# A change to a kernel

A Trainium2 kernel in Tile. Each change is traced through the code before it is run; then its result is given, and at the end why.

## The inputs

From the reference program:

~~~python
D_MODEL = 1024
BATCH = 1
SEQ = 1024
DEPTH = 1
DEC_BATCH = 8
DEC_SEQ = 4
PAST_LEN = 8192
PAGE_SIZE = 128
GDN_HEADS = 4
GDN_DK = 128
GDN_DV = 128
MLSTM_HEADS = 4
MLSTM_DQK = 64
MLSTM_DV = 64
SSD_HEADS = 4
SSD_HEAD_DIM = 64
SSD_GROUPS = 2
SSD_STATE = 128
CONV_WIDTH = 4
FFN_CONV_WIDTH = 3
D_FF = 2816
CHUNK = 64
EPS = 1e-6
GDN_QK = GDN_HEADS * GDN_DK
GDN_V = GDN_HEADS * GDN_DV
MLSTM_QK = MLSTM_HEADS * MLSTM_DQK
MLSTM_V = MLSTM_HEADS * MLSTM_DV
SSD_INNER = SSD_HEADS * SSD_HEAD_DIM
SSD_BC = SSD_GROUPS * SSD_STATE
D_MIX = GDN_V + MLSTM_V + SSD_INNER
CONV_DIM = 2 * GDN_QK + GDN_V + SSD_INNER + 2 * SSD_BC
IN_COLS = CONV_DIM + GDN_V + 2 * GDN_HEADS + 2 * MLSTM_QK + 2 * MLSTM_V + 2 * MLSTM_HEADS + SSD_INNER + SSD_HEADS
CONV_SIZES = (GDN_QK, GDN_QK, GDN_V, SSD_INNER, SSD_BC, SSD_BC)
REST_SIZES = (GDN_V, GDN_HEADS, GDN_HEADS, MLSTM_QK, MLSTM_QK, MLSTM_V, MLSTM_V,
              MLSTM_HEADS, MLSTM_HEADS, SSD_INNER, SSD_HEADS)
~~~

The reference program's inputs, by name, type and shape:

~~~text
x_prompt: float32 [1, 1024, 1024]
x_sample: float32 [8, 4, 1024]
state_conv: float32 [1, 8, 3, 2304]
state_gdn: float32 [1, 8, 4, 128, 128]
state_mlstm_c: float32 [1, 8, 4, 64, 64]
state_mlstm_n: float32 [1, 8, 4, 64]
state_mlstm_m: float32 [1, 8, 4]
state_ssd: float32 [1, 8, 4, 64, 128]
state_ffn_conv: float32 [1, 8, 2, 2816]
norm_mix_pre: float32 [1, 1024]
norm_mix_post: float32 [1, 1024]
norm_ffn_pre: float32 [1, 1024]
norm_ffn_post: float32 [1, 1024]
w_in: float32 [1, 1024, 4116]
conv_w: float32 [1, 4, 2304]
conv_b: float32 [1, 2304]
gdn_a_log: float32 [1, 4]
gdn_dt_bias: float32 [1, 4]
gdn_norm: float32 [1, 128]
mlstm_i_bias: float32 [1, 4]
mlstm_f_bias: float32 [1, 4]
mlstm_norm: float32 [1, 64]
ssd_a_log: float32 [1, 4]
ssd_dt_bias: float32 [1, 4]
ssd_d: float32 [1, 4]
ssd_norm: float32 [1, 256]
w_out: float32 [1, 1024, 1024]
ffn_w_up: float32 [1, 1024, 5632]
ffn_conv_w: float32 [1, 3, 2816]
ffn_conv_b: float32 [1, 2816]
ffn_w_down: float32 [1, 2816, 1024]
~~~

## The kernel

This version passes the check below. Parts that the changes do not touch are left out, as marked.

~~~python
from contextlib import ExitStack, nullcontext
from itertools import chain
import concourse.bass as bass
import concourse.tile as tile
from concourse import mybir
from concourse._compat import with_exitstack
F32 = mybir.dt.float32
F32R = mybir.dt.float32r
AF = mybir.ActivationFunctionType
ALU = mybir.AluOpType
AX = mybir.AxisListType
PSUM = bass.MemoryType.PSUM
DRAM = bass.MemoryType.DRAM
P = 128
D = 1024
SEQ = 1024
DB = 8
DS = 4
NS = DB * DS
T = SEQ + NS
KD = D // P
KH = KD // 2
G = 352
NG = 3
Q = 264
NQ = 4
LASTP = SEQ - (NQ - 1) * Q
PLAIN = 4
AHEAD = 400
NCH = SEQ // P
DFF = 2816
NF = DFF // P
EPS = 1e-6
NEG = -1e30
PARTS = ((0, 1), (1, 6), (6, 10), (10, 14), (14, 18), (18, 22))
SEC = dict(gq=0, gk=512, gv=1024, sx=1536, sb=1792, sc=2048, gg=2304, ga=2816, gb=2820,
           mq=2824, mk=3080, mv=3336, mo=3592, mi=3848, mf=3852, sz=3856, sdt=4112)
UNITS = [("gdn", h, (("gk", h, 4 + h), ("gq", h, h), ("gv", h, 8 + h))) for h in range(4)]
UNITS += [("ssd", g, (("sb", g, 14 + g), ("sc", g, 16 + g), ("sx", g, 12 + g))) for g in range(2)]
UNITS += [("ml", p, (("mk", p, None), ("mq", p, None), ("mv", p, None))) for p in range(2)]
U_GDN, U_SSD, U_ML = 0, 4, 6
U_MIX = 2
GATES = [("gg", h) for h in range(4)] + [("mo", 0), ("mo", 1), ("sz", 0), ("sz", 1)]
FILL = [0, 2, 1, ("mo", 0), 3, 4, ("sz", 0), ("mo", 1), 5, ("sz", 1), 6, 7, ("gg", 0), ("gg", 1), ("gg", 2), ("gg", 3)]
TILE_ORDER = [(s, i) for _, _, ts in UNITS for s, i, _ in ts] + GATES
V_NPRE, V_NPOST, V_FPRE, V_FPOST = 0, 8, 16, 24
V_CW, V_CB = 32, 32 + 72
V_FW, V_FB = 122, 122 + 66
V_GN, V_MN, V_SN = 210, 211, 212
V_BIAS, V_ALOG, V_SGN = 214, 215, 216
V_D = 217
V_DC = 217 + 4
NV = V_DC + 1
FIRST = 1500
WAIT = dict(
    inv4=3140, blocks_in=7470, blocks_out=12000, inv=1760, out=3400, rows=3000, exp=690, gdn_unit=3720,
# ... lines 57 to 63 stand in the diff
FIN = 2
RSTD = [(1, 1), (1, 6), (2, 4)]
KS = (4, 5, 6, 7, 0, 1, 2, 3)
B16 = 16
LEVELS = (16, 32)
C_ID = 0
C_NEG = 128
C_LOW = 256
C_LV = C_LOW + 32
C_MH = C_LV + 128 * len(LEVELS)
C_MG = C_MH + 32
C_OB = C_MG + 16
NC_ = C_OB + P // B16
def constants():
    import numpy as np
    c = np.zeros((P, NC_ + 2 * P), np.float32)
    j, i = np.arange(P)[:, None], np.arange(P)[None, :]
    c[:, C_ID:C_ID + P] = np.eye(P)
    c[:, C_NEG:C_NEG + P] = np.where(j <= i, 0.0, NEG)
    c[:, NC_:NC_ + P] = np.where((j <= i) & (j // DS == i // DS), 0.0, NEG)
    c[:, NC_ + P:] = np.where(j < i, -1.0, 0.0)
    x = np.arange(2 * B16)[None, :]
    c[:, C_LOW:C_LOW + 2 * B16] = np.where((j % (2 * B16) // B16 == x // B16) & (j % B16 < x % B16), -1.0, 0.0)
    for n, s in enumerate(LEVELS):
        c[:, C_LV + P * n:C_LV + P * n + P] = ((j // s) % 2 == 1) & (j // (2 * s) == i // (2 * s)) & ((i // s) % 2 == 0)
    c[:, C_OB:C_OB + P // B16] = j // B16 == np.arange(P // B16)[None, :]
    b, h = (j % NS) // DS, j // NS
    x = np.arange(32)[None, :]
    c[:, C_MH:C_MH + 32] = (x // DB == h) & (x % DB == b)
    x = np.arange(16)[None, :]
    c[:, C_MG:C_MG + 16] = (x // DB == h // 2) & (x % DB == b)
    return c
class Weave:
    def __init__(self, before):
        self.before = before
        self.now = 0.0
        self.streams = []
    def add(self, gen, rank):
        self.streams.append([rank, gen, self.now, None])
        self.streams.sort(key=lambda s: s[0])
    def run(self, until):
        while not until():
            free = [s for s in self.streams if s[3] is None or s[3]()]
            s = next((s for s in free if s[2] <= self.now), None)
            if s is None:
                self.now = min(s[2] for s in free)
                continue
            s[3] = None
            try:
                with self.before() if s[0] < 8 else nullcontext():
                    v = next(s[1])
            except StopIteration:
                self.streams.remove(s)
                continue
            s[2] = self.now
            if callable(v):
                s[3] = v
            else:
                s[2] += v
def drain(gen):
    while True:
        try:
            next(gen)
        except StopIteration as e:
            return e.value
class Carve:
    def __init__(self, *parts):
        self.parts = [[p, 0] for p in parts]
    def tile(self, shape, dtype, name=None, bufs=None):
        n = 1
        for d in shape[1:]:
            n *= d
        for q in self.parts:
            p, at = q
            if at + n <= p.shape[1]:
                q[1] = at + n
                t = p[:, at:at + n]
                if len(shape) > 2:
                    names = " ".join("abcd"[:len(shape) - 1])
                    t = t.rearrange(f"p ({names}) -> p {names}",
                                    **{"abcd"[i]: shape[i + 1] for i in range(len(shape) - 1)})
                return t
        raise ValueError(name)
MIX = {("gg", h): h for h in range(4)} | {("mo", p): 4 + p for p in range(2)} | {("sz", g): 6 + g for g in range(2)}
def bc(ap, ax, n):
    a = ap.unsqueeze(ax)
    s = list(a.shape)
    s[ax] = n
    return a.to_broadcast(s)
@with_exitstack
def kernel_body(ctx: ExitStack, tc: tile.TileContext, I, O):
    nc = tc.nc
    weave = Weave(lambda: tc.high_priority(offset=FIRST))
    def mm(out, **kw):
        r = kw["rhs"]
        n = 1
        for d in r.shape[1:]:
            n *= d
        weave.now += max(n, 64) * (1 if r.dtype == F32R else 4) / 2.4
        return nc.tensor.matmul(out, **kw)
    def tr(out, in_, identity):
        weave.now += identity.shape[-1] * 2 / 2.4
        return nc.tensor.transpose(out, in_, identity)
    others = []
    def act(**kw):
        i = nc.scalar.activation(**kw)
        if kw["func"] in (AF.Exp, AF.Tanh, AF.Gelu_apprx_tanh):
            others.append(i)
        return i
    stt = nc.vector.scalar_tensor_tensor
    vtt = nc.vector.tensor_tensor
    vts = nc.vector.tensor_scalar
    gtt = nc.gpsimd.tensor_tensor
    gcopy = nc.gpsimd.tensor_copy
    dma = nc.sync.dma_start
    cst = ctx.enter_context(tc.tile_pool(name="cst", bufs=1))
    low, left, right = ExitStack(), ExitStack(), ExitStack()
    wp = ctx.enter_context(tc.tile_pool(name="wp", bufs=2))
    hnp = low.enter_context(tc.tile_pool(name="hnp", bufs=1))
    mxc = left.enter_context(tc.tile_pool(name="mxc", bufs=1))
    accp = ctx.enter_context(tc.tile_pool(name="accp", bufs=2, space=PSUM))
    sump = ctx.enter_context(tc.tile_pool(name="sump", bufs=1, space=PSUM))
    drp = ctx.enter_context(tc.tile_pool(name="drp", bufs=1, space=DRAM))
    vec = cst.tile([P, NV], F32, name="vec")
    con = mxc.tile([P, NC_], F32, name="con")
    cw2 = mxc.tile([P, 90], F32, name="cw2")
    conv_o = mxc.tile([P, 18, 27], F32, name="conv_o")
    st_conv = mxc.tile([P, 18, 24], F32, name="st_conv")
    ones = cst.tile([P, P], F32, name="ones")
    kons = cst.tile([P, 5], F32, name="kons")
    one1, half, mhalf, epsc = (kons[:, i:i + 1] for i in range(4))
    for ap, x in ((ones, 1.0), (one1, 1.0), (half, 0.5), (mhalf, -0.5), (epsc, EPS)):
        with tc.high_priority(offset=2 * FIRST):
            nc.gpsimd.memset(ap, x)
    ident = con[:, C_ID:C_ID + P]
    def col(v, p=P, p0=0):
        return vec[p0:p0 + p, v:v + 1]
    x1_dram = drp.tile([NQ, P, KD, Q], F32, name="x1_dram")
    hid_dram = drp.tile([NF, P, T], F32, name="hid_dram")
    rows_dram = drp.tile([16, SEQ], F32, name="rows_dram")
    samp_dram = drp.tile([9, 4, NS], F32, name="samp_dram")
    groups = [slice(g * G, (g + 1) * G) for g in range(NG)]
    quarters = [slice(q * Q, (q + 1) * Q) for q in range(NQ)]
    def load_w(src, kk, w=None, parts=None, cuts=1, tt=gtt):
        if w is None:
            w = wp.tile([P, kk, P], F32, name="w", bufs=3)
        wh, wl = parts or [wp.tile([P, kk, P], F32R, name=f"w{x}") for x in "hl"]
        for c in range(cuts):
            ks = slice(kk * c // cuts, kk * (c + 1) // cuts)
            dma(out=w[:, ks], in_=src[:, ks])
# ... lines 214 to 222 stand in the diff
            mm(ps[:, :n], lhsT=wh[:, k, :], rhs=xh, start=(k == ks[0]), stop=False)
            mm(ps[:, :n], lhsT=wh[:, k, :], rhs=xl, start=False, stop=False)
# ... lines 225 to 230 stand in the diff
    def halves():
        hw.extend(hnp.tile([P, T], F32R, name=f"h{i}") for i in range(2 * KD))
    rs = [None] * NG
    def new_rs(g):
        rs[g] = mxc.tile([P, G], F32, name=f"rs{g}")
        return rs[g]
    def scaled(out, ps, g, a, b):
        r = rs[g][:, a:b]
        if len(out.shape) == 3:
            ps, r = (t.rearrange("p (b t) -> p b t", t=DS) for t in (ps[:, a:b], r))
        else:
            ps = ps[:, a:b]
        vtt(out=out, in0=ps, in1=r, op=ALU.mult)
    def rstd_of(r, ssum, pool=sump, name="po"):
        n = ssum[0].shape[-1]
        ps = pool.tile([P, 512], F32, name=name)[:, :n]
        for s in ssum:
            mm(ps, lhsT=ones, rhs=s, start=(s is ssum[0]), stop=(s is ssum[-1]))
        r = ps if r is None else r
        log = nc.scalar.activation(out=r, in_=ps, func=AF.Ln, scale=1.0 / D, bias=epsc)
        in_order(log, tables[-1])
        nc.scalar.activation(out=r, in_=r, func=AF.Exp, scale=-0.5)
        return r
    def in_order(later, earlier):
        tc.add_manual_dep(later.ins, earlier.ins.name,
                          mybir.DependencyInfo(mybir.DependencyClass.NoSync, mybir.DependencyReason.DATA),
                          reason="order of the activation tables")
    tables = []
    def log_tables():
        t = nc.scalar.preload_act_table_set("natural_log_exp_and_others")
        for i in others:
            in_order(t, i)
        others.clear()
        tables.append(t)
    def split_scaled(x, k, vcol, g):
        xh, xl = hn_operand(k, g)
        act(out=xh, in_=x, func=AF.Copy, scale=col(vcol + k))
        stt(out=xl, in0=x, scalar=col(vcol + k), in1=xh.bitcast(F32), op0=ALU.mult, op1=ALU.subtract)
    def square_sum(pool, x, ss, k):
        sq = ss[k] if k < len(ss) else pool.tile(list(x.shape), F32, name="sq1", bufs=2)
        act(out=sq, in_=x, func=AF.Square)
        if k == KD - 1 and len(ss) > 1:
            vtt(out=ss[0], in0=ss[0], in1=ss[1], op=ALU.add)
        if k == KD - 1 or k >= len(ss):
            i = k % 2 if k < KD - 1 else 0
            (gtt if len(ss) > 1 and k % 2 == 0 else vtt)(out=ss[i % len(ss)], in0=ss[i % len(ss)], in1=sq, op=ALU.add)
    def sums(pool, name, n=2, w=G):
        return [pool.tile([P, w], F32, name=f"{name}{i}") for i in range(n)]
    order = ExitStack()
    order.enter_context(tc.manual_schedule(engines={mybir.EngineType.PE}))
    with tc.high_priority(offset=2 * FIRST):
        warm = sump.tile([P, 512], F32, name="po")
        for _ in range(WARM):
            nc.tensor.matmul(warm[:, :P], lhsT=ones, rhs=ones, start=True, stop=True)
    log_tables()
    with tc.high_priority(offset=2 * FIRST):
        dma(out=vec, in_=I["vec"])
    n1 = right.enter_context(tc.tile_pool(name="n1", bufs=1, side="right"))
    vts(out=cw2, in0=vec[:, V_CW:V_CW + 90], scalar1=0.5, scalar2=None, op0=ALU.mult)
    with ExitStack() as ph:
        mbp = ph.enter_context(tc.tile_pool(name="mbp", bufs=3, space=PSUM))
        mcp = ph.enter_context(tc.tile_pool(name="mcp", bufs=2, space=PSUM))
        nat = ph.enter_context(tc.tile_pool(name="nat", bufs=1))
        cvp = ph.enter_context(tc.tile_pool(name="cvp", bufs=2))
        unp = ph.enter_context(tc.tile_pool(name="unp", bufs=2))
        ngam = nat.tile([P, NCH, 8], F32, name="ngam")
        neg = nat.tile([P, NCH, 4], F32, name="neg")
        beta = nat.tile([P, NCH, 4], F32, name="beta")
        dtc = nat.tile([P, NCH, 4], F32, name="dtc")
        scol = nat.tile([P, NCH, 4], F32, name="scol")
        em = nat.tile([P, NCH, 4], F32, name="em")
        scl = nat.tile([P, 9], F32, name="scl")
        sneg = nat.tile([P, 8], F32, name="sneg")
        kqG = nat.tile([P, 2, P], F32, name="kqG")
        vG = nat.tile([P, P], F32, name="vG")
        kqM = nat.tile([P, 3, P], F32, name="kqM")
        kqS = nat.tile([P, 3, P], F32, name="kqS")
        nc.gpsimd.memset(kqM, 0.0)
        nc.gpsimd.memset(kqS[:, 2, :], 0.0)
        hgn = kons[:, 4:5]
        def sample_view(ap):
            return ap.rearrange("p (b t) -> p b t", t=DS)
        def tile_w(s, i):
            if (s, i) in early:
                return early.pop((s, i))
            return load_w(I["w_in"][TILE_ORDER.index((s, i))], KD)
        gated = {}
        def gate(s, i, m):
            w = tile_w(s, i)
            room = cvp.tile([P, 1083], F32, name="pre") if s != "mo" else None
# ... lines 321 to 327 stand in the diff
                    continue
                th = room[:, groups[(g + 1) % NG]]
                act(out=th, in_=x[:, a:b], func=AF.Tanh, scale=0.5)
                n = b
                if s == "gg":
                    n = min(max(512 * min(max(done["outs"] - 2 * i, 0), 2), a), b)
                    gated[i] = b
                    if n < b:
                        stt(out=mix[m][:, n:b], in0=th[:, n - a:], scalar=1.0, in1=x[:, n:b], op0=ALU.add, op1=ALU.mult)
                if n > a:
                    stt(out=x[:, a:n], in0=th[:, :n - a], scalar=1.0, in1=x[:, a:n], op0=ALU.add, op1=ALU.mult)
                    if s == "gg":
                        vtt(out=mix[m][:, a:n], in0=mix[m][:, a:n], in1=x[:, a:n], op=ALU.mult)
        LK = 1084
        def samp(ap):
            return ap[:, 1027:1083].rearrange("p (b s) -> p b s", s=7)[:, :, 0:DS]
        def samples_of(pre):
            return pre[:, 1027:1083].rearrange("p (b s) -> p b s", s=7)
        def conv_in(t, pre=None):
            if pre is None:
                pre = cvp.tile([P, 1083], F32, name="pre")
            nc.gpsimd.memset(pre[:, 0:3], 0.0)
            gcopy(out=samples_of(pre)[:, :, 0:3], in_=st_conv[:, t, :].rearrange("p (b s) -> p b s", s=3))
            return pre
        def conv_scaled(pre, ps, g):
            if g < 2:
                scaled(pre[:, 3 + g * G:3 + (g + 1) * G], ps, g, 0, G)
            else:
                scaled(pre[:, 3 + 2 * G:1027], ps, g, 0, 320)
                scaled(samples_of(pre)[:, :, 3:7], ps, g, 320, 352)
        def conv_tile(s, i, t, y):
            begun = early_pre.pop((s, i), None)
            pre = conv_in(t) if begun is None else begun
            if begun is None:
                w = tile_w(s, i)
# ... lines 363 to 369 stand in the diff
                a, b = g * G, (g + 1) * G if g < 2 else 1080
                act(out=y[:, a:b], in_=pre[:, a + 3:b + 3], func=AF.Identity, bias=cw2[:, 72 + t:73 + t],
                    scale=cw2[:, 4 * t + 3:4 * t + 4])
                for j in (2, 1, 0):
                    stt(out=y[:, a:b], in0=pre[:, a + j:b + j], scalar=cw2[:, 4 * t + j:4 * t + j + 1], in1=y[:, a:b],
                        op0=ALU.mult, op1=ALU.add)
                if g == 2:
                    gcopy(out=conv_o[:, t, 0:3], in_=pre[:, 1024:1027])
                    gcopy(out=conv_o[:, t, 3:27].rearrange("p (b s) -> p b s", s=3), in_=blk[:, :, 4:7])
                th = act(out=pre[:, a:b], in_=y[:, a:b], func=AF.Tanh)
                if begun is not None:
                    in_order(th, rows_ln[0])
                stt(out=y[:, a:b], in0=pre[:, a:b], scalar=1.0, in1=y[:, a:b], op0=ALU.add, op1=ALU.mult)
# ... lines 383 to 389 stand in the diff
                    scaled(y[:, 2 * G:SEQ], ps, g, 0, 320)
                    scaled(samp(y), ps, g, 320, 352)
        unit = {}
        live, have, at = set(), set(), {}
        done = dict(begun=0, gdn=0, outs=0, half=0, sub=0, pres=0, ml=0, mlp=0, ssdp=0)
        def settled(n, t):
            yield lambda: n in have
            yield max(0.0, at[n] + t - weave.now)
        def unit_tiles(u):
            kind, i, ts = UNITS[u]
            if u == U_MIX:
                kq, v = mkq, mv
            else:
                live.add(u)
                kq = unp.tile([P, 2, LK], F32, name="kq")
                v = unp.tile([P, LK], F32, name="v")
            unit[u] = kq, v
            def tile(n, s, ti, t):
                y = v if n == 2 else kq[:, n, :]
                if t is None:
                    yield from plain_tile(s, ti, y)
                else:
                    yield from conv_tile(s, ti, t, y)
                if kind == "gdn":
                    dst = vG if n == 2 else kqG[:, n, :]
                    gcopy(out=sample_view(dst[:, NS * i:NS * i + NS]), in_=samp(y))
                elif kind == "ssd" and n < 2:
                    for q in range(2):
                        h = 2 * i + q
                        gcopy(out=sample_view(kqS[:, n, NS * h:NS * h + NS]), in_=samp(y))
                else:
                    dst = kqM if kind == "ml" else kqS
                    for q in range(2):
                        h = 2 * i + q
                        gcopy(out=sample_view(dst[64 * q:64 * q + 64, n, NS * h:NS * h + NS]),
                              in_=samp(y[64 * q:64 * q + 64]))
                left.remove(n)
            left = [0, 1, 2]
            for n, (s, ti, t) in enumerate(ts):
                if (s, ti) in early_pre:
                    weave.add(tile(n, s, ti, t), 8)
                else:
                    yield from tile(n, s, ti, t)
            yield lambda: not left
        def fill():
            todo = [n for n in FILL if n not in have]
            while todo:
                def can(n):
                    if type(n) is int:
                        return (n == U_MIX and "rows" in have) or (n != U_MIX and len(live) < 2)
                    return "rows" in have and MIX[n] < 5 or done["gdn"] >= 2 * (U_MIX - U_GDN + 1)
                n = next((n for n in todo if can(n)), None)
                if n is None:
                    yield lambda: any(can(n) for n in todo)
                    continue
                todo.remove(n)
                if type(n) is tuple:
                    yield from gate(*n, MIX[n])
                else:
                    yield from unit_tiles(n)
                have.add(n)
                at[n] = weave.now
            have.add("all")
        early, early_pre, rows_ln = {}, {}, []
        def begin(rw):
            pres = [rw.tile([P, 1083], F32, name=x) for x in ("lf", "li")]
            sp = rw.tile([36, T], F32, name="rsp")
            raw = rw.tile([P, T], F32, name="raw")
            def tile_of(t):
                return t[:, :D].rearrange("p (k c) -> p k c", c=P)
            room = unp.tile([P, 2, LK], F32, name="kq")
            whole = [wp.tile([P, KD, P], F32, name="w", bufs=3), tile_of(room[:, 0, :]), tile_of(room[:, 1, :])]
            high = [wp.tile([P, KD, P], F32R, name="wh"), n1.tile([P, KD, P], F32R, name="wh1"),
                    tile_of(unp.tile([P, LK], F32R, name="v"))]
            low = [wp.tile([P, KD, P], F32R, name="wl")] + [n1.tile([P, KD, P], F32R, name=f"wl{i}") for i in (1, 2)]
            ws = list(zip(whole, high, low))
            srcs = [I["w_sm"]] + [I["w_in"][j] for j in range(2)]
            sums_x = []
            banks = [(accp, "acc")] * 2 + [(mbp, "mb")] * 3 + [(mcp, "mc")] * 2 + [(mbp, "mb"), (accp, "acc")]
            def finish(g, ps):
                with tc.high_priority(offset=FIRST):
                    scaled(raw[:, groups[g]], ps[0], g, 0, G)
# ... lines 472 to 478 left out
            for g in range(NG):
# ... lines 480 to 484 left out
                with tc.high_priority(offset=2 * FIRST) if g < 1 else nullcontext():
                    for k0, k1 in ([(0, 1), (1, 2)] if g < 1 else [(0, 2)]) + [(k, k + 2) for k in range(2, KD, 2)]:
                        x = n1.tile([P, 2, G], F32, name="xg", bufs=XB)
# ... lines 488 to 507 left out
                for k in range(KD):
                    xh, xl = hn_operand(k, g)
                    for (w, wh, wl), p in zip(ws, ps):
                        mm(p[:, :G], lhsT=wh[:, k, :], rhs=xh, start=(k == 0), stop=False)
                        mm(p[:, :G], lhsT=wh[:, k, :], rhs=xl, start=False, stop=False)
                        mm(p[:, :G], lhsT=wl[:, k, :], rhs=xh, start=False, stop=(k == KD - 1))
# ... lines 514 to 530 left out
        def small_rows(rw, raw, sp):
# ... lines 532 to 553 left out
            yield WAIT["rows1"]
# ... lines 555 to 606 left out
            yield WAIT["rows2"]
# ... lines 608 to 612 left out
            have.add("rows")
        def sample_rows():
            yield WAIT["rows3"]
# ... lines 616 to 780 left out
        pre, early_gdn = {}, {}
        def gdn_starts(gw):
            for j in range(8):
# ... lines 784 to 786 left out
                E = gw.tile([P, 4, P], F32, name="E", bufs=3)
                ef = E.rearrange("p u c -> p (u c)")
                dma(out=ef, in_=rows_dram[h, ts].partition_broadcast(P))
                yield WAIT["rows"]
# ... lines 791 to 812 left out
        def gdn_blocks(gw, j, kqs, v, E, egl, kw, NT, nk, tq, tmp):
            yield WAIT["kk"]
# ... lines 815 to 831 left out
        def gdn_scans(gw):
            for j in range(8):
# ... lines 834 to 837 left out
                for u in range(4):
# ... lines 839 to 841 left out
                    if u == 0:
                        kqs, egl, QT, kw, tq = pre.pop(j)
                        po = sump.tile([P, 512], F32, name="po").rearrange("p (u d) -> p u d", d=P)
# ... lines 845 to 847 left out
                    else:
# ... lines 849 to 853 left out
                        mm(po[:, u, :], lhsT=kqs[u][:, 1, :], rhs=S, start=True, stop=False)
# ... lines 855 to 868 left out
                    mm(po[:, u, :], lhsT=QT[:, u, :], rhs=P2, start=(S is None), stop=True)
# ... lines 870 to 873 left out
                ps = yield from gdn_out(gw, 4, po, tq)
# ... lines 875 to 955 left out
        def ml_scans(mw, Cb):
            for j in range(4):
# ... lines 958 to 963 left out
                for u in range(4):
# ... lines 965 to 967 left out
                    po = mcp.tile([P, 512], F32, name="mc")[:, :130]
                    for q in range(2):
                        mm(po, lhsT=E[:, q, u, :], rhs=va[:, u, q:q + 2, :], start=(q == 0), stop=(q == 1 and c == 0))
                    if c > 0:
                        mm(po, lhsT=kq[:, 1, tiles[u]], rhs=Cb, start=False, stop=True)
# ... lines 973 to 977 left out
                    num = po.rearrange("p (h d) -> p h d", h=2)
# ... lines 979 to 1002 left out
        def ssd_batch(sw, g, b, Ht, yss):
# ... lines 1004 to 1039 left out
            for u in range(4):
                ps = mbp.tile([P, 512], F32, name="mb")
                mm(ps[:, :P], lhsT=bn[:, u, :], rhs=xw[:, u].rearrange("p h d -> p (h d)"), start=True, stop=True)
                po = mcp.tile([P, 512], F32, name="mc")[:, :256].rearrange("p (h d) -> p h d", h=2)
                xdu = xd[:, u].rearrange("p h d -> p (h d)")
                for q in range(2):
                    mm(po[:, q], lhsT=E[:, q, u, :], rhs=xdu, start=True, stop=(Ht is None))
                    if Ht is not None:
                        mm(po[:, q], lhsT=eg[:, q, u * P:(u + 1) * P], rhs=Ht, start=False, stop=True)
# ... lines 1049 to 1057 left out
                for q in range(2):
                    dr = slice(64 * q, 64 * q + 64)
                    vtt(out=yss[:, u, 128 * g + 64 * q:128 * g + 64 * q + 64], in0=po[:, q, dr],
# ... lines 1061 to 1110 left out
        def sample_gdn(sw):
# ... lines 1112 to 1135 left out
            xs = sw.tile([P, 2, P], F32, name="xs")
            nc.scalar.copy(out=xs, in_=psx)
# ... lines 1138 to 1142 left out
            tr(ps[:, :P], xs[:, 0, :], ident)
# ... lines 1144 to 1154 left out
            mm(ps[:, :P], lhsT=xs[:, 1, :], rhs=ident, start=False, stop=True)
# ... lines 1156 to 1172 left out
            have.add("gdn samples")
        def sample_ml(sw, sx):
# ... lines 1175 to 1237 left out
            yield WAIT["s_norm"]
# ... lines 1239 to 1257 left out
            have.add("ml samples")
        def sample_ssd(sw):
            hs = [sw.tile([P, DB, P], F32, name="hs") for g in range(2)]
            xxs = cvp.tile([P, 1083], F32, name="pre")
# ... lines 1262 to 1319 left out
            have.add("ssd samples")
# ... lines 1321 to 1333 left out
        with tc.tile_pool(name="rw", bufs=1) as rw:
            weave.add(begin(rw), 8)
            weave.add(fill(), 9)
            weave.run(lambda: "rows" in have)
# ... lines 1338 to 1342 left out
        with tc.tile_pool(name="gw", bufs=1) as gw:
# ... lines 1344 to 1349 left out
        with tc.tile_pool(name="sw", bufs=1) as sw:
# ... lines 1351 to 1353 left out
        with tc.tile_pool(name="mw", bufs=1) as mw:
# ... lines 1355 to 1365 left out
        weave.run(lambda: "all" in have)
# ... lines 1367 to 1386 left out
        def product(m, w, q, pool):
            if m == 0:
                sqs[q] = on.tile([P, 2, Q], F32, name="ss", bufs=4)
            ps = yield from dense(pool, w, operand, KS, q, Q)
# ... lines 1391 to 1396 left out
        def finish(q):
            yield lambda: "left" in have if q == 1 else q == 0 or ("x", q - 1) in have
            xs = [new_pre()[:, :KH * Q].rearrange("p (k g) -> p k g", k=KH) if q == 1 else
                  on.tile([P, KH, Q], F32, name=f"x{i}") for i in range(2)]
            for i in range(2):
                dma(out=xs[i], in_=I["xQ"][q][:, KH * i:KH * i + KH])
            if q == 1:
                yield lambda: ("x", 0) in have
            yield WAIT["f_wait"]
# ... lines 1406 to 1409 left out
            for i in range(2):
# ... lines 1411 to 1413 left out
                vtt(out=xs[i], in0=xs[i], in1=m, op=ALU.add)
                dma(out=x1_dram[q, :, ks], in_=xs[i])
                if i == 0:
                    act(out=sx, in_=xs[i], func=AF.Square)
                    vtt(out=sx[:, 0:2], in0=sx[:, 0:2], in1=sx[:, 2:4], op=ALU.add)
                else:
                    for a in (0, 2):
                        act(out=sx[:, 2:4], in_=xs[i][:, a:a + 2], func=AF.Square)
                        vtt(out=s if a else sx[:, 0:2], in0=sx[:, 0:2], in1=sx[:, 2:4], op=ALU.add)
            for k in range(KD):
                act(out=mix[k][:, quarters[q]], in_=xs[k // KH][:, k % KH], func=AF.Copy, scale=col(V_FPRE + k))
            have.add(("x", q))
            yield WAIT["f_rows"][q]
            r = rstd_of(None, [s[:, 0, :], s[:, 1, :]], accp, "acc")
# ... lines 1428 to 1432 left out
            have.add(("normed", q))
        def tile_w(t):
            return t[:, :D].rearrange("p (k c) -> p k c", c=P)
        held = {}
        def hold(m, parts=None):
            held[m] = load_w(I["w_out"][m], KD, parts=parts, tt=vtt if m in (4, 7) else gtt)
        def project_first():
            for m in range(KD):
                with tc.high_priority(offset=300) if m == 1 else nullcontext():
                    w = load_w(I["w_out"][m], KD)
                for q in range(2):
                    yield from product(m, w, q, accp)
# ... lines 1445 to 1452 left out
            for m in range(4):
                yield from product(m, held[m], 2, accp)
            have.add("half")
        def project_last():
# ... lines 1457 to 1472 left out
            have.add("projected")
        onstack = ExitStack()
        on = onstack.enter_context(tc.tile_pool(name="on", bufs=1, side="right"))
        smp_done = lambda: all(x + " samples" in have for x in ("gdn", "ml", "ssd"))
        with tc.tile_pool(name="smp", bufs=1) as smp:
# ... lines 1478 to 1482 left out
            weave.run(lambda: "half" in have and smp_done())
# ... lines 1484 to 1486 left out
    with ExitStack() as ph:
# ... lines 1488 to 1492 left out
        have.add("left")
        def new_n(i, dtype=F32R):
            return fn.tile([P, T], dtype, name=f"n{i}") if i < 11 else hnp.tile([P, T], dtype, name="h12")
        def pieces(u, rooms):
# ... lines 1497 to 1502 left out
            for q in range(2 * u, 2 * u + 2):
                yield lambda: ("normed", q) in have
            vtt(out=B[0][0], in0=B[0][1], in1=B[0][0], op=ALU.subtract)
            yield WAIT["f_piece"] / 2
            vtt(out=B[0][1], in0=B[1][1], in1=B[0][1], op=ALU.subtract)
            yield WAIT["f_piece"] / 2
            vtt(out=B[1][1], in0=B[1][1], in1=B[0][0], op=ALU.subtract)
            split(6, B[1][1])
            yield WAIT["f_piece"]
            split(5, B[0][0])
            yield WAIT["f_piece"]
            split(7, B[0][1])
            yield WAIT["f_piece"]
            vtt(out=B[1][0], in0=B[1][0], in1=B[1][1], op=ALU.subtract)
            if u == 1:
                yield lambda: ("plain", 1) in have
# ... lines 1519 to 1523 left out
        def make_pieces():
            yield lambda: "projected" in have
            yield from pieces(0, {p: [(fn, f"n{2 * i + j}") for j in range(2)] for i, p in enumerate((6, 5, 7, 4))})
            for q in range(NQ):
                yield lambda: ("normed", q) in have
# ... lines 1529 to 1535 left out
            have.add("pieces")
# ... lines 1537 to 1634 left out
        class fast:
# ... lines 1636 to 1660 left out
            def run(self, p, u):
# ... lines 1662 to 1667 left out
                if first:
                    self.banks[u, b] = (accr if b else accp).tile([P, 512], F32, name="acc")[:, :Q]
# ... lines 1670 to 1693 left out
        def up():
            yield lambda: "projected" in have
            pres = [new_pre() for f in range(PLAIN)]
            for q in range(NQ):
                yield lambda: ("normed", q) in have
                for f in range(PLAIN):
                    ps = yield from dense(accr, held["up", f], operand, KD, q, Q)
                    gate_in(pres[f], q, None, ps)
                have.add(("plain", q))
            yield lambda: "pieces" in have
# ... lines 1704 to 1776 left out
        def down(m, w, q, qi, hid):
            nf = len(hid)
            ps = drain(dense(accr, w, lambda k, q: [t[:, quarters[q]] for t in hid[k]], nf, q, Q))
# ... lines 1780 to 1790 left out
        def final(q):
            x = fp.tile([P, KD, Q], F32, name="xf", bufs=2)
            dma(out=x, in_=x1_dram[q])
            r = rstd_of(None, ssum[q], accp, "acc")
# ... lines 1795 to 1839 left out
def pack(inputs):
# ... lines 1841 to 1844 left out
    w["xT"] = xt.T.reshape(KD, P, NG, G).transpose(2, 1, 0, 3)
# ... lines 1846 to 1924 left out
~~~

## The check

Each version is built for the chip and then run in the instruction-level simulator with its race detector on. The run must end, and the outputs must be finite and agree with the reference within bounds. A version can fail by a data race, a semaphore race, a deadlock, NaN or inf, wrong values, a read of memory that it has not written, or a refusal by the build. The simulator fills memory that was never written with NaN and refuses most reads of bytes that still belong to an earlier tile. Tile gives a tile its slot at its first write; tiles of one tag take their slots in the order in which the code first writes them, while other ready work may be reordered; a deadlock over slots is found when the kernel is built.

## Change 1, to the kernel above

~~~diff
--- before.py
+++ after.py
@@ -57,7 +57,7 @@
     norms=2680, kk=3700, scan1=460, scan2=1130, scan3=480, norm=6000, ml_unit=1120, ml_decay=1780, ml_kq=1330,
     ml_kw=1020, ml_scan=1070, ml_post=3000, gate=5000, ssd_x=1540, ssd_b=1170, ssd_decay=4000, ssd_scan=1020,
     ssd_unit=6650, ssd_post=2800, s_decay=3970, state=430, s_hop=2530, outer=760, s_ml=3230, s_out=2100,
-    s_norm=6310, rows1=9000, rows2=6960, rows3=8500, f_rows=(20000, 22000, 16000, 12500), f_wait=7000, f_piece=2600,
+    s_norm=6310, rows1=13500, rows2=6960, rows3=8500, f_rows=(20000, 22000, 16000, 12500), f_wait=7000, f_piece=2600,
 )
 WARM = 8
 XB = 4
@@ -214,9 +214,9 @@
             nc.scalar.copy(out=wh[:, ks], in_=w[:, ks])
             tt(out=wl[:, ks], in0=w[:, ks], in1=wh[:, ks].bitcast(F32), op=ALU.subtract)
         return wh, wl
-    def dense(pool, w, xs, kk, g, n=G):
+    def dense(pool, w, xs, kk, g, n=G, name="acc"):
         wh, wl = w
-        ps = pool.tile([P, 512], F32, name="acc")
+        ps = pool.tile([P, 512], F32, name=name)
         ks = range(kk) if type(kk) is int else kk
         for k in ks:
             xh, xl = xs(k, g)
@@ -225,6 +225,10 @@
             mm(ps[:, :n], lhsT=wl[:, k, :], rhs=xh, start=False, stop=(k == ks[-1]))
             yield 0
         return ps
+    turn = [0]
+    def mixer_dense(w, g):
+        turn[0] = (turn[0] + 1) % 3 if "rows" in have else 1
+        return dense(accp if turn[0] else sump, w, hn_operand, KD, g, name="acc" if turn[0] else "po")
     hw = []
     def hn_operand(k, g):
         return hw[k][:, groups[g]], hw[KD + k][:, groups[g]]
@@ -321,7 +325,7 @@
             x = room if s == "gg" else mix[m]
             for g in range(NG):
                 a, b = g * G, (g + 1) * G
-                ps = yield from dense(accp, w, hn_operand, KD, g)
+                ps = yield from mixer_dense(w, g)
                 scaled(x[:, a:b], ps, g, 0, G)
                 if s == "mo":
                     act(out=x[:, a:b], in_=x[:, a:b], func=AF.Tanh, scale=0.5)
@@ -363,7 +367,7 @@
             blk = samples_of(pre)
             for g in range(NG):
                 if begun is None:
-                    ps = yield from dense(accp, w, hn_operand, KD, g)
+                    ps = yield from mixer_dense(w, g)
                     conv_scaled(pre, ps, g)
                 else:
                     yield lambda: rows_ln
@@ -383,7 +387,7 @@
         def plain_tile(s, i, y):
             w = tile_w(s, i)
             for g in range(NG):
-                ps = yield from dense(accp, w, hn_operand, KD, g)
+                ps = yield from mixer_dense(w, g)
                 if g < 2:
                     scaled(y[:, g * G:(g + 1) * G], ps, g, 0, G)
                 else:
~~~

### Trace

1. The diff, hunk by hunk.
   - `rows1` goes from 9000 to 13500. It is a number that one generator, `small_rows`, yields to the weave.
   - `dense` gains `name="acc"` and uses it as the tag of its PSUM tile `[P, 512]` F32.
   - New `turn` and `mixer_dense`: before `"rows" in have` the turn is 1. Afterwards it cycles over 0, 1, 2. At 0 the tile comes from `sump` under tag `po`, otherwise from `accp` under tag `acc`.
   - `gate`, `conv_tile` and `plain_tile` call `mixer_dense(w, g)` in place of `dense(accp, ...)`.

2. `rows1`. `Weave.run` adds the number to `s[2]`, which only moves the point at which the stream is resumed. It creates no instruction. It shifts when `have.add("rows")` happens, and so when `turn` starts to cycle. No data ordering depends on it: the scans that read the rows are added only after `weave.run(lambda: "rows" in have)`, and Tile makes the semaphores from the traced order. This place closes.

3. The new `name` argument. The other callers (`product`, `up`, `down`) leave it out and get `acc`, as before. In `mixer_dense`, `hn_operand`, `have` and `sump` are looked up in the enclosing function. `hn_operand` is defined just below and `have` later in the same function body, both before any call from `fill`. Name resolution is sound.

4. Operand legality. The `po` tile is `[P, 512]` F32, 2048 bytes per partition, one bank, the same as `acc`. `dense` writes `ps[:, :352]`, 1408 bytes, inside the bank. `start=(k == ks[0])` is on the first of the 24 matmuls, so the written-bits are cleared by the group itself. Could stale bits of an earlier `po` tenant leak in? The Trainium skill's PSUM page says that the first matmul with that flag clears the bank's bits over the quadrants it writes; M is 128, so all four quadrants. `scaled` reads PSUM with one PSUM input on the vector engine, which is legal. No new bank is taken: `sump` already owns one for `po`.

5. Slots. `accp` has `bufs=2`, `sump` has `bufs=1`. Tag `po` therefore has one slot, and its users must follow one another whole. Who else uses it?
   - `warm`, at the head, finished long before.
   - `rstd_of` by default, `pool=sump, name="po"`.
   - `gdn_scans`: `po = sump.tile([P, 512], F32, name="po")` at `u == 0`.

   The last one matters, since it runs after `rows`, in the phase in which `turn` cycles.

6. How long does a scan hold `po`? It is created at `u == 0`, then written in each trip: `mm(po[:, u, :], lhsT=kqs[u][:, 1, :], rhs=S, start=True, stop=False)` and `mm(po[:, u, :], lhsT=QT[:, u, :], rhs=P2, start=(S is None), stop=True)` for u = 0, 1, 2, 3. Then `ps = yield from gdn_out(gw, 4, po, tq)` reads it. The lines that yield inside the u loop are left out. The table has `scan1=460, scan2=1130, scan3=480`, three waits named for this chain, which depends on itself through `S` and `P2`. The printed `yield from gdn_out` shows that this is a generator, advanced by the weave in pieces.

7. How long does the dense hold it? `dense` does `yield 0` after every k, eight times per group. Each k issues three matmuls of 352 columns, adding about 3 · 352 / 2.4 = 440 to `weave.now`, so a group spans about 3520. After each yield, `run` takes the lowest-ranked stream that is due. `fill` has rank 9 and goes behind any lower-ranked one.

8. First trips by hand. Before `rows`, `turn[0]` is 1, so every group uses `accp`. After `rows`: first call gives (1+1)%3 = 2, `accp`; second gives 0, `sump` with `po`; third gives 1; fourth 2; fifth 0 again. So one group in three goes to `po`. After `rows` the list `FILL` still holds many entries: unit 2 and `("mo", 0)` both require `"rows" in have`, and the later units wait on `len(live) < 2`, so they are projected while earlier GDN units are still being consumed. The `gg` gates even read `done["outs"]`, the progress of GDN outputs, while they run.

9. The question: can a dense on `po` and a scan on `po` overlap in issue order, and what then? `order.enter_context(tc.manual_schedule(engines={mybir.EngineType.PE}))` keeps the PE instructions in the order in which the code issues them; Tile may not reorder them to escape. Suppose the scan's trip u = 0 has been issued, the generator yields, and `fill` starts a group with turn 0. That group's first matmul is the first write of a new `po` tile, so it needs the single slot. The slot is released only after all accessors of the scan's `po`, among them the matmuls of u = 1, 2, 3. Those are issued later on PE, behind the blocked matmul. PE waits for a release that only PE's later instructions can bring: a cycle.

10. The reverse case. The dense has issued k = 0 to 3 into `po`, yields 0, and a due scan stream issues its u = 0 matmul into a new `po`. It waits for the dense tile's release, which needs k = 4 to 7 and the `scaled` read, all behind it on PE. A cycle again.

11. Does any line keep the two apart? `mixer_dense` tests only `"rows" in have`; it does not look at whether a scan holds `po`, and the printed lines of `gdn_scans` take `po` without asking about the dense. A half-unit scan of four trips costs about 4 · (460 + 1130 + 480) = 8280 by the table, eight such halves, against dense groups of about 3520 with one in three on `po`. Avoiding every overlap would need luck of timing over dozens of groups.

12. For contrast, `accp` with two slots has `fill` as its steady mixer user, with each group finished and then read in order, so it had no such nesting. The scans of the other kinds use `mcp` and `mbp`, so `po` had been left to the GDN chain in this phase. That points to the same finding.

13. Weighing. The operands, bank size, written-bits and names hold. The data flow is guarded by Tile, so a race or wrong values is not indicated. The remaining fault is one slot with two interleaved holders on an in-order PE; it is met when the kernel is built, before any run. The one doubt is the unseen yields inside the scan's u loop, though step 10 needs only the dense's own printed `yield 0`. The forecast is a slot deadlock found at build.

Verdict before the run: it deadlocks (chance of passing: 8 in 100).

### Result

The version deadlocked.

~~~text
DeadlockException: Deadlock detected!
Tile h8_6837 (needed by I-6895, InstDMACopy from kernel.py::1119) is waiting for a slot of tag 'h8' (without tag= or offset=, a tile's tag is its name) of pool 'hnp' (bufs=1); all of that tag's slots are held by h8_160.
Tile h9_6838 (needed by I-6896, InstDMACopy from kernel.py::1119) is waiting for a slot of tag 'h9' (without tag= or offset=, a tile's tag is its name) of pool 'hnp' (bufs=1); all of that tag's slots are held by h9_161.
Tile h11_6840 (needed by I-6899, InstDMACopy from kernel.py::1092) is waiting for a slot of tag 'h11' (without tag= or offset=, a tile's tag is its name) of pool 'hnp' (bufs=1); all of that tag's slots are held by h11_163.
Tile wh_2430 (needed by I-2433, InstTensorCopy from kernel.py::214) is waiting for a slot of tag 'wh' (without tag= or offset=, a tile's tag is its name) of pool 'wp' (bufs=2); all of that tag's slots are held by wh_1810, wh_2135.
Tile w_3361 (needed by I-3364, InstDMACopy from kernel.py::213) is waiting for a slot of tag 'w' (without tag= or offset=, a tile's tag is its name) of pool 'wp' (bufs=3); all of that tag's slots are held by w_2429, w_2780, w_3127.
Tile pre_2777 (needed by I-2778, InstMemset from kernel.py::353) is waiting for a slot of tag 'pre' (without tag= or offset=, a tile's tag is its name) of pool 'cvp' (bufs=2); all of that tag's slots are held by pre_1806, pre_2426.
Tile E_2312 (needed by I-2313, InstDMACopy from kernel.py::793) is waiting for a slot of tag 'E' (without tag= or offset=, a tile's tag is its name) of pool 'gw' (bufs=3); all of that tag's slots are held by E_1084, E_1358, E_2011.
Tile po_1996 (needed by I-2001, InstMatmult from kernel.py::163) is waiting for a slot of tag 'po' (without tag= or offset=, a tile's tag is its name) of pool 'sump' (bufs=1); all of that tag's slots are held by po_1943.
[cut]
~~~

## Trying a fix

Step 10 found it: the five ids between po_1996 and I-2001 (kernel.py::163, in `mm`) suit a scan, so po_1943, holding `sump`'s only slot, is likely a dense group. The other lines printed before [cut] queue behind it. `po` needs whole, exclusive turns.

~~~diff
--- before.py
+++ after.py
@@ -226,8 +226,10 @@
             yield 0
         return ps
-    turn = [0]
+    turn, scanning = [0], set()
     def mixer_dense(w, g):
         turn[0] = (turn[0] + 1) % 3 if "rows" in have else 1
-        return dense(accp if turn[0] else sump, w, hn_operand, KD, g, name="acc" if turn[0] else "po")
+        if turn[0] or scanning:
+            return (yield from dense(accp, w, hn_operand, KD, g))
+        return drain(dense(sump, w, hn_operand, KD, g, name="po"))
     hw = []
     def hn_operand(k, g):
@@ -836,4 +838,5 @@
         def gdn_scans(gw):
             for j in range(8):
+                scanning.clear()
                 h, b = divmod(j, 2)
                 t0 = 512 * b
@@ -846,4 +849,5 @@
                     if u == 0:
                         kqs, egl, QT, kw, tq = pre.pop(j)
+                        scanning.add(j)
                         po = sump.tile([P, 512], F32, name="po").rearrange("p (u d) -> p u d", d=P)
                     c = 4 * b + u
~~~

`drain` issues all 24 matmuls on `po` and the caller's `scaled` reads follow with no yield, so step 10's order is gone. `scanning` sends groups to `accp` from a scan's `po` until its next trip, which removes step 9's. After the eighth trip it stays set, so later groups use `accp`. Left-out code that holds `po` across yields outside the scans, or a slot order upset by the moved resume times, remains a risk. It should pass. Chance of passing: 80 in 100.

The patched version passed the check.

The run confirms that whole turns on `po` remove the deadlock; the patched version was not run on a chip. It cures the fault and keeps the third bank. It gives up interleaving inside a `po` group and, after the eighth trip, `po` for projections. The two parts, `drain` and `scanning`, were not tested apart. Not five but four ids lie between `po_1996` and I-2001; that reading, and that the other waits "queue behind it", are guesses at left-out lines.

## Why change 1 failed

The rule comes from the code and the message: with one slot and a fixed PE order, a tile's first matmul may be issued only after the last PE instruction on the tile before it. Before the change, the projections stayed on `acc`, so no printed line of `dense` could hold `po` across its `yield 0` while a scan ran. Nothing reached a chip, since the build stopped.

On a chip. The build stops while the instructions are being ordered, so no program exists and nothing reaches a chip.

The trace in hindsight. The forecast was right, by the right cause. Steps 9 and 10 decided it. Step 10 is the firmer, since `yield 0` is printed; step 9 leaned on yields inside the scan's u loop, which are left out.

Recounted: three matmuls of 352 columns at 2.4 give 440, eight give 3520; 460 + 1130 + 480 = 2070, times four 8280; the turn runs 2, 0, 1, 2, 0. All agree.

Step 6 overstates one point: the matmul with `rhs=S` stands under an `else:`, and the second has `start=(S is None)`, so a trip without a state likely issues only the second; the finding does not depend on it. Step 12 is incomplete on `accp`: `begin` lists it too, in `banks = [(accp, "acc")] * 2 + ...`. Step 10 is wrong in one detail: the `scaled` read is not behind the blocked matmul on PE, since `scaled` runs on the vector engine; it waits there for the matmul of k = 7, which is behind on PE, so the cycle stands. The result does not show the yields doubted in step 13. The patched version keeps `rows1=13500` and passes, which agrees with step 2.

To carry over. When a change moves a generator's PSUM tile to a tag with one slot, list every other user of that tag and check whether a yield lets one issue its first matmul while the other still has matmuls to issue on an engine whose order is fixed.
